# A change to a kernel

A Trainium2 kernel in raw Bass. Each change is traced through the code before it is run; then its result is given, and at the end why.

## The inputs

From the reference program:

~~~python
D_MODEL = 1024
BATCH = 1
SEQ = 512
DEPTH = 1
DEC_BATCH = 1
DEC_SEQ = 32
PAST_LEN = 256
CHUNK = 64
N_META = 16
ROPE_THETA = 500000.0
EPS = 1e-6
QBLOCK = 128
A_HEADS = 8
A_NOPE = 64
A_ROPE = 32
A_V = 64
A_QRANK = 256
A_KVRANK = 128
A_SCALE = (A_NOPE + A_ROPE) ** -0.5
B_HEADS = 8
B_HEAD_DIM = 64
B_ROT = B_HEAD_DIM // 4
B_SCALE = B_HEAD_DIM ** -0.5
IDX_HEADS = 8
IDX_DIM = 64
IDX_ROT = IDX_DIM // 4
IDX_TOPK = 256
IDX_W_SCALE = (IDX_HEADS * IDX_DIM) ** -0.5
PEER_HEADS = 8
PEER_DKEY = 128
N_KEYS = 128
N_EXPERTS = N_KEYS * N_KEYS
PEER_TOPK = 16
PEER_BLOCK = 256
IN_SPLITS = (A_QRANK, A_KVRANK, A_ROPE, B_HEADS * B_HEAD_DIM, B_HEAD_DIM, B_HEAD_DIM,
             IDX_HEADS * IDX_DIM, IDX_HEADS, IDX_DIM, D_MODEL, D_MODEL)
IN_COLS = A_QRANK + A_KVRANK + A_ROPE + B_HEADS * B_HEAD_DIM + 2 * B_HEAD_DIM + IDX_HEADS * IDX_DIM + IDX_HEADS + IDX_DIM + 2 * D_MODEL
kernel_name = 'hybrid_mla_dsa_peer_stream_step'
~~~

The reference program's inputs, by name, type and shape:

~~~text
x_prompt: float32 [1, 512, 1024]
x_sample: float32 [1, 32, 1024]
cache_a_latent: float32 [1, 1, 256, 128]
cache_a_kpe: float32 [1, 1, 256, 32]
cache_b_k: float32 [1, 1, 256, 64]
cache_b_v: float32 [1, 1, 256, 64]
cache_b_idx_k: float32 [1, 1, 256, 64]
meta_tokens: float32 [16, 1024]
ln1_g: float32 [1, 1024]
w_in: float32 [1, 1024, 3688]
a_q_norm_g: float32 [1, 256]
a_kv_norm_g: float32 [1, 128]
a_w_uq: float32 [1, 256, 768]
a_w_ukv: float32 [1, 128, 1024]
a_qk_g: float32 [1, 2, 96]
b_qk_g: float32 [1, 2, 64]
w_o_a: float32 [1, 512, 1024]
w_o_b: float32 [1, 512, 1024]
w_out: float32 [1, 1024, 1024]
ln2_g: float32 [1, 1024]
peer_wq: float32 [1, 1024, 1024]
peer_subkeys: float32 [1, 8, 2, 128, 64]
peer_u: float32 [1, 16384, 1024]
peer_v: float32 [1, 16384, 1024]
~~~

## The kernel

This version passes the check below. Parts that the changes do not touch are left out, as marked.

~~~python
import numpy as np
import concourse.bass as bass
from concourse import mybir
F32 = mybir.dt.float32
F32R = mybir.dt.float32r
BF16 = mybir.dt.bfloat16
U32 = mybir.dt.uint32
ALU = mybir.AluOpType
ACT = mybir.ActivationFunctionType
AX_X = mybir.AxisListType.X
P = 128
D = 1024
DC = D // P
SEQ, DEC, META, PAST = 512, 32, 16, 256
# ... lines 15 to 24 left out
H = 8
NOPE, ROPE, AV = 64, 32, 64
AQK = NOPE + ROPE
QRANK, KVRANK = 256, 128
HD = 64
# ... lines 30 to 41 left out
COLS = C_IW + H
PJ = COLS // 4
assert PJ * 4 == COLS and PJ <= 512
NKEY = 128
PH = 8
TOPE = 16
# ... lines 48 to 93 left out
def project(nc, io, m, sem):
    pl = Plan(nc, m.free)
# ... lines 96 to 106 left out
    pl = Plan(nc, m.ring + 2 * 4 * H * DEC)
# ... lines 108 to 119 left out
    ident = m.ident
# ... lines 121 to 128 left out
    with psum("ps_x", [P, DC, P]) as ps_x, psum("ps_pj", [P, 2, 512]) as ps_pj, \
# ... lines 130 to 135 left out
        s_step = sem("a_step")
# ... lines 137 to 155 left out
        s_qk = sem("a_qk")
# ... lines 157 to 169 left out
        before = {6: 5, 4: 6, 0: 4}
# ... lines 171 to 173 left out
        def _(sp):
            sp.dma_start(x2[0][0:DEC, :], io.x_sample[:, :]).then_inc(s_x[0], 16)
            sp.dma_start(x2[0][DEC:DEC + META, :], io.meta_tokens[:, :]).then_inc(s_x[0], 16)
            sp.dma_start(latc[:, :], io.lat_t[:, :]).then_inc(s_early, 16)
            sp.dma_start(w_ukv[:, :], io.w_ukv[:, :]).then_inc(s_early, 16)
            sp.dma_start(ln1[:, :], io.ln1[:, :]).then_inc(s_early, 16)
            sp.dma_start(gains[:, :], io.gains[:, :]).then_inc(s_early, 16)
            sp.dma_start(kpec[:, :, :], io.cache_kpe[:, :].rearrange("(a p) r -> p a r", p=P)).then_inc(s_early, 16)
            for c in range(4):
                sp.dma_start(w_tok[:, c, :, :], io.w_tok[c, :, :, :]).then_inc(s_win[c], 16)
            sp.dma_start(tabs[:, :, :], io.tabs[:, :, :]).then_inc(s_small, 16)
            sp.dma_start(qg[:, :], io.q_gain[:, :]).then_inc(s_small, 16)
            sp.dma_start(w_uq[:, :, :], io.w_uq[:, :, :]).then_inc(s_small, 16)
            sp.dma_start(x2[1][:, :], io.x_prompt[0:P, :]).then_inc(s_x[1], 16)
            for n, t in enumerate(FIRST):
                sp.wait_ge(s_norm, n + 1)
                buf = pr[n]
                for dst, c0, w in OUT_COLS:
# ... lines 192 to 194 left out
                    else:
                        sp.dma_start(io.new_s[dst][:, :], buf[0:DEC, c0:c0 + w]).then_inc(s_out[n], 16)
                        sp.dma_start(io.new_p[dst][0:META, :],
                                     buf[DEC:DEC + META, c0:c0 + w]).then_inc(s_out[n], 16)
            sp.wait_ge(s_out[0], 16 * 5 * 2)
            sp.wait_ge(s_out[1], 16 * 5)
        @block.gpsimd
        def _(pool):
            nc.gpsimd.memset(ident[:, :], 0.0).then_inc(s_ident, 1)
# ... lines 204 to 207 left out
        def _(act):
            act.dma_start(m.bik_at(KCACHE, PAST)[0:HD], io.bk_t[:, :]).then_inc(s_cache, 16)
            act.dma_start(m.bik_at(KCACHE, PAST)[HD:P], io.ik_t[:, :]).then_inc(s_cache, 16)
            for a in range(2):
                act.dma_start(m.vb_of(5 + a), io.cache_bv[P * a:P * (a + 1), :]).then_inc(s_cache, 16)
# ... lines 213 to 221 left out
            def tr_out(key):
                t, kind, g = key
# ... lines 224 to 250 left out
            def mm_out(t, kind):
                r = rows_of(t) if t < NT else P
                for j in range(2):
                    act.wait_ge(s_mm, mm_index[(t, kind, j)] + 1)
# ... lines 255 to 260 left out
                    else:
# ... lines 262 to 265 left out
                        nc.scalar.copy(m.va_of(t)[0:r, 4 * j:4 * j + 4, :], kv[:, :, NOPE:]).then_inc(s_mmc, 1)
# ... lines 267 to 303 left out
        def _(dve):
# ... lines 305 to 310 left out
            def x_scale(t):
                r, n = rows_of(t), nth[t]
                dve.wait_ge(s_x[n], 16 if t < 4 else 32)
                if n:
                    dve.wait_ge(s_xT, DC * n)
                step(v.tensor_tensor_reduce(out=xs[0:r, :], in0=x2[n][0:r, :], in1=x2[n][0:r, :],
                                            scale=1.0, scalar=0.0, op0=ALU.mult, op1=ALU.add,
                                            accum_out=stx[0:r, 0:1]), s_step)
                v.tensor_scalar(stx[:, 1:2], stx[:, 0:1], 1.0 / D, EPS, ALU.mult, ALU.add).then_inc(s_ms_x, 1)
                dve.wait_ge(s_rt_x, n + 1)
                step(v.reciprocal(stx[:, 3:4], stx[:, 2:3]), s_step)
                step(v.tensor_scalar(xs[0:r, :], x2[n][0:r, :], stx[0:r, 3:4], None, ALU.mult), s_xs)
# ... lines 323 to 387 left out
            def qk_norm(t):
# ... lines 389 to 419 left out
                if new:
                    tab = tabs[0:r, t, :]
                    rotate(q[:, :, NOPE:], tab[:, 0:ROPE], tab[:, ROPE:2 * ROPE], H, ROPE // 2).then_inc(s_qk, 1)
# ... lines 423 to 437 left out
        def _(pe):
            def x_transposes(t):
# ... lines 440 to 443 left out
                for c in range(DC):
                    nc.tensor.transpose(ps_x[:, c, 0:r], xs[0:r, P * c:P * (c + 1)],
                                        ident[0:r, 0:r]).then_inc(s_xT, 1)
# ... lines 447 to 458 left out
            def turn(key):
                t, kind, g = key
# ... lines 461 to 471 left out
                else:
                    pe.wait_ge(s_qk, turn_of[t] + 1)
# ... lines 474 to 519 left out
GROUP = 32
# ... lines 521 to 528 left out
KEEP = 32
# ... lines 530 to 532 left out
WRING = 4
UNITS = 3 * H
U = 2
PASSES = [(0, 1), (2,), (3,), (4,)]
NP = len(PASSES)
CHUNKS = 3 * DC + DC + 1 + PH + 2
# ... lines 539 to 546 left out
def first_block(i):
    return BLOCKS.index((i, 0))
# ... lines 549 to 564 left out
def ticks_at(b):
    p = b // SLOTS + 1
    if p >= NP:
# ... lines 568 to 571 left out
def places(nc, m):
    pl = Plan(nc, m.mid)
    m.buf_q = pl("bufq", [P, H, P])
    m.buf_b = pl("bufb", [P, H, P])
    m.free = pl.at
# ... lines 577 to 583 stand in the diff
    m.rel = pl("rel", [P, 2, KPROMPT])
    m.logit = pl("logit", [P, 2, KPROMPT])
    m.prob = pl("prob", [P, 2, KPROMPT])
    m.prob_t = pl("probT", [P, 2, 4, P])
    m.early = pl("early", [P, H, META])
    m.early_t = pl("earlyT", [P, P])
    m.best = pl("best", [P, 8])
    m.mx = pl("mx", [P, 2, 2])
    m.total = pl("total", [P, 2, H])
# ... lines 593 to 600 stand in the diff
    m.inv_n = pl("invn", [P, NSUMS])
    m.wch = [pl(f"wch{i}", [P, D]) for i in range(WRING)]
    m.sc = pl("sc", [P, GROUPS, PH2, 2, NKEY])
# ... lines 604 to 636 left out
    m.wide_mt = first("widemt", [P, DC, P + DEC])
    m.wide_sg = first("widesg", [P, 2, DC, P + DEC])
    assert first.at <= m.late
    first = Plan(nc, m.late)
    m.qh0 = first("qh0", [P, PH, DEC])
    m.sc0 = first("sc0", [P, 1, PH2, 2, NKEY])
    m.wide_h = first("wideh", [P, DC, P + DEC + META])
    m.key0 = first("key0", [P, 2, D])
    assert first.at <= m.cached, (first.at, m.cached)
def stream(nc, io, m, sem):
    vm, bias_a, bias_b, buf_q, buf_b, buf_h = m.vm, m.bias_a, m.bias_b, m.buf_q, m.buf_b, m.buf_h
    oab, qh, score = m.oab, m.qh, m.score
    rel, logit, prob = ([x[:, a, :] for a in range(2)] for x in (m.rel, m.logit, m.prob))
    prob_t = [m.prob_t[:, a, :, :] for a in range(2)]
    ln1, qg, px, pst, inv_n = m.ln1, m.qg, m.px, m.pst, m.inv_n
# ... lines 652 to 657 stand in the diff
    sq = m.rel[:, :, :].rearrange("p a k -> p (a k)")
    spin = m.logit[:, :, :].rearrange("p a k -> p (a k)")
    cq = m.prob[:, 0, 0:2 * P].rearrange("p (a k) -> p a k", a=2)
# ... lines 661 to 663 left out
    early, early_t, best, mx, total, inv, sg, part = m.early, m.early_t, m.best, m.mx, m.total, m.inv, m.sg, m.part
    xb, hrows, st, wch, sc, work, cand, top, val = m.xb, m.hrows, m.st, m.wch, m.sc, m.work, m.cand, m.top, m.val
# ... lines 666 to 669 left out
    qh0, sc0, wide_h, key0 = m.qh0, m.sc0, m.wide_h, m.key0
    hot = cand[:, :, :].rearrange("p h (i j) -> p (h i) j", i=TOPE)
    ident = m.ident
# ... lines 673 to 698 left out
    def keys(i):
        return META + P * (tile(i) + 1) if tile(i) < 4 else PAST + DEC
    def chunks(i):
        if tile(i) < 4:
            return [(META + P * j, P, j) for j in range(tile(i) + 1)]
        return [(0, P, 5), (P, P, 6), (PAST, DEC, 4)]
    def value(kind, h, r, j):
        return m.va_of(j)[0:r, h, :] if kind == "mla" else m.vb_of(j)[0:r, :]
# ... lines 707 to 711 left out
    def scored(i, u):
        q, nk = queries(i), keys(i)
# ... lines 714 to 719 stand in the diff
        q, nk = queries(i), keys(i)
        x = buf[0:q, 0:nk]
# ... lines 722 to 724 left out
    def heads_at(i):
        if i:
            return ps_f[:, 0:2, :].rearrange("p x (c k) -> p x c k", c=4)
        return ps_f[:, 2, 0:2 * 4 * DEC].rearrange("p (x c k) -> p x c k", x=2, c=4)
    def rows_at(i, c):
        return ps_f[:, c // 4, P * (c % 4):P * (c % 4) + P] if i else ps_f[:, 2, DEC * c:DEC * (c + 1)]
# ... lines 731 to 738 left out
    G_AT, Z_AT, O_AT, LN_AT, Q_AT = 0, 2 * DC, 3 * DC, 4 * DC, 4 * DC + 1
    ASKED = [PH2 * a + b for b in range(PH2) for a in range(GROUPS)]
# ... lines 741 to 748 stand in the diff
    def loads_of(p, j):
        return place[(p, j)] // WRING + 1
    def uses_of(p, j):
        n = place[(p, j)]
        return sum((j < K_AT and j != LN_AT) or j >= J_AT for _, j in loads[n % WRING:n + 1:WRING])
    def gate_at(p, k):
        n = 6 * len(PASSES[p])
        j, r = divmod(k, n)
        return (j, 0 if r == n // 3 else 1) if 0 <= j < DC and r in (n // 3, 2 * n // 3) else None
    def tanh_at(p, k):
        n = 6 * len(PASSES[p])
        j, r = divmod(k, n)
        return j if 0 <= j < DC and r == 2 * n // 3 + 1 else None
    psum = lambda name, shape: nc.psum_tensor(name, shape, F32)
    with psum("ps_h", [P, D]) as ps_h, psum("ps_v", [P, QD]) as ps_v, \
            psum("ps_f", [P, 5, 512]) as ps_f, nc.Block() as block:
# ... lines 765 to 770 stand in the diff
        s_xsn = sem("s_xsn")
        s_xt = sem("s_xt")
        s_ht = sem("s_ht")
# ... lines 774 to 785 left out
        s_pairc = sem("s_pairc")
        s_qk = sem("s_qk")
        s_qkt = sem("s_qkt")
        s_qkc = sem("s_qkc")
        s_new = sem("s_new")
        s_vm = sem("s_vm")
        s_x = [sem(f"s_x{a}") for a in range(2)]
        s_wl = [sem(f"s_wl{i}") for i in range(WRING)]
        s_wu = [sem(f"s_wu{i}") for i in range(WRING)]
        s_step = sem("s_step")
# ... lines 796 to 809 left out
        s_ot = sem("s_ot")
        s_otc = sem("s_otc")
        s_sig = sem("s_sig")
# ... lines 813 to 822 left out
        s_sc = sem("s_sc")
# ... lines 824 to 829 left out
        s_h = sem("s_h")
        s_xc = sem("s_xc")
# ... lines 832 to 841 left out
        def _(sp):
            def load(p, j, src, n=D):
                if place[(p, j)] >= WRING:
                    p0, j0 = loads[place[(p, j)] - WRING]
                    if j0 == LN_AT:
                        sp.wait_ge(s_xs, PASSES[p0][-1] + 1)
                    elif K_AT <= j0 < J_AT:
                        sp.wait_ge(s_key, blocks_through(p0) + 1)
                    else:
                        sp.wait_ge(s_wu[slot_of(p0, j0)], uses_of(p0, j0))
                sp.dma_start(wch[slot_of(p, j)][:, 0:n], src).then_inc(s_wl[slot_of(p, j)], 16)
            def load_gate(p, n):
                j, a = divmod(n, 2)
                load(p, G_AT + n, io.w_gate[DC * a + j, :, :, :].rearrange("p c k -> p (c k)"))
            def load_x(i):
                t = tile(i)
                if i >= 2:
                    sp.wait_ge(s_xc, first_block(i - 1))
                if t < 4:
                    sp.dma_start(xb[i % 2][:, :], io.x_prompt[P * t:P * (t + 1), :]).then_inc(s_x[i % 2], 16)
                else:
                    sp.dma_start(xb[i % 2][0:DEC, :], io.x_sample[:, :]).then_inc(s_x[i % 2], 16)
            for p, members in enumerate(PASSES):
                if p:
                    i, = members
                    t = tile(i)
                    sp.wait_ge(s_key, blocks_through(p - 1) + 1)
                    sp.dma_start(xin, io.x_prompt[P * t:P * (t + 1), :]).then_inc(s_xin, 16)
                    sp.wait_ge(s_av, 2 * H * i)
                    sp.dma_start(gains, io.gains[:, :]).then_inc(s_gt, 16)
# ... lines 872 to 895 stand in the diff
                for n in range(PH):
                    load(p, Q_AT + n, io.peer_wq[ASKED[n], :, :, :].rearrange("p c k -> p (c k)"))
                if p:
                    for r in range(2):
                        load(p, K_AT + r, io.keyb[r, :, :])
            for a in range(2):
                sp.wait_ge(s_out[a], 16 * GROUPS * ((NB + 1 - a) // 2))
            sp.wait_ge(s_new, 16 * 5 * (NP - 1))
        @block.gpsimd
        def _(pool):
# ... lines 906 to 911 stand in the diff
                    pool.wait_ge(s_pick, k // TOPE + 1)
                elif k == 0:
# ... lines 914 to 919 left out
                at = bass.IndirectOffsetOnAxis(ap=index[:, n % 2, k:k + 1].bitcast(U32), axis=0)
                pool.indirect_dma_start(rows[c % RING][:, :, :].rearrange("p a d -> p (a d)"), None,
# ... lines 922 to 937 stand in the diff
                    cols, deep = (512, 2) if c < 3 else (COLS - 3 * 512, DC)
                    w = use(p, J_AT + j)[:, 0:cols * deep].rearrange("p (c k) -> p c k", c=deep)
                    for b in range(deep):
                        k = 2 * (j % 4) + b
                        ins = nc.tensor.matmul(ps_f[:, 2 + c % 2, 0:cols], buf_h[:, k, :], w[:, b, :],
                                               start=(k == 0), stop=(k == DC - 1))
                    ins.then_inc(s_wu[slot_of(p, J_AT + j)], 1)
            def turn_latents(i):
                pe.wait_ge(s_latn, i - 1)
                for j, src in enumerate((pr[:, 0:P], pr[:, P:2 * P], pr[:, C_KV:C_KPE])):
                    ins = nc.tensor.transpose(ps_f[:, 4, P * j:P * (j + 1)], src, ident[:, :])
                ins.then_inc(s_lt, 1)
            def up(p, i):
                pe.wait_ge(s_ltc, i - 1)
                pe.wait_ge(s_prq, 4 * (i - 1))
                w = [use(p, U_AT + k) for k in range(2)]
                for j in range(2):
                    for k in range(2):
                        ins = nc.tensor.matmul(ps_f[:, 2 + j, 0:4 * AQK], cq[:, k, :], w[k][:, 4 * AQK * j:4 * AQK * (j + 1)],
# ... lines 957 to 962 stand in the diff
                ins.then_inc(s_wu[slot_of(p, V_AT)], 1)
            def turn_pairs(i):
                pe.wait_ge(s_norm, i - 1)
                pe.wait_ge(s_upc, 4 * (i - 1))
                for g in range(3):
                    for j, n in enumerate(range(4 * g, 4 * g + 4) if g < 2 else [H]):
                        ins = nc.tensor.transpose(ps_f[:, g, P * j:P * (j + 1)],
                                                  pr[:, C_B + 2 * HD * n:C_B + 2 * HD * (n + 1)], ident[:, :])
                    ins.then_inc(s_pair, 1)
            def turn_heads(i):
                pe.wait_ge(s_qk, i - 1)
                for bank, src, g in ((3, qf, 0), (4, qf, 1), (0, kf, 0), (1, kf, 1)):
                    if bank < 2:
                        pe.wait_ge(s_pairc, 3 * (i - 2) + bank + 1)
# ... lines 977 to 979 left out
            def scores(i, u):
                kind, h = unit(u)
                q, nk = queries(i), keys(i)
                if u == 0 and i >= 2:
                    pe.wait_ge(s_pairc, 3 * (i - 1))
# ... lines 985 to 1019 left out
            def turn_early(i, u):
# ... lines 1021 to 1023 left out
                nc.tensor.transpose(turned()[:, 0, :], early[:, :, :].rearrange("p h k -> p (h k)"),
                                    ident[:, :]).then_inc(s_pmt, 1)
            def values_early(i, u):
                e = earlies(i, u)
                pe.wait_ge(s_pmc, e + 1)
                nc.tensor.matmul(ps_f[:, 4, :], early_t[:, :], vm[:, e % 2, :], start=False, stop=True).then_inc(s_ave, 1)
            def values(i, u):
                kind, h = unit(u)
# ... lines 1032 to 1034 left out
                if h == 0:
# ... lines 1036 to 1038 left out
                    if i == 1 and kind == "mla":
                        pe.wait_ge(s_vm, 16 * 2 * H)
# ... lines 1041 to 1048 left out
            def turn_out(i):
                q = queries(i)
                pe.wait_ge(s_o, 2 * i + 2)
                for x in range(2):
                    for c in range(4):
                        ins = nc.tensor.transpose(heads_at(i)[:, x, c, 0:q], heads_of(i)[0:q, x, P * c:P * (c + 1)],
                                                  ident[0:q, 0:q])
                    ins.then_inc(s_ot, 1)
            def use(p, j):
                pe.wait_ge(s_wl[slot_of(p, j)], 16 * loads_of(p, j))
                return wch[slot_of(p, j)]
            def gate(p, j, a):
                n = width_of(p)
                if a == 0:
                    if DC * p + j:
                        pe.wait_ge(s_sig, DC * p + j)
                w = use(p, G_AT + 2 * j + a)[:, :].rearrange("p (c k) -> p c k", c=DC)
                for k in range(DC):
# ... lines 1067 to 1077 stand in the diff
                w = use(p, Z_AT + j)[:, :].rearrange("p (x c k) -> p x c k", x=2, c=4)
                for x in range(2):
                    for k in range(4):
                        ins = nc.tensor.matmul(blended(p, j)[:, x, :], w[:, x, k, :], ot_of(p)[:, x, k, 0:n],
                                               start=(k == 0), stop=(k == 3))
                ins.then_inc(s_wu[slot_of(p, Z_AT + j)], 1)
            def out(p, k):
                pe.wait_ge(s_mt, DC * (p + 1))
                w = use(p, O_AT + k)
# ... lines 1087 to 1095 left out
                ins.then_inc(s_wu[slot_of(p, O_AT + k)], 1)
# ... lines 1097 to 1104 left out
            def ask(p, n):
# ... lines 1106 to 1114 left out
                ins.then_inc(s_wu[slot_of(p, Q_AT + n)], 1)
            def key_scores(p, i, g, heads=range(PH2)):
                pe.wait_ge(s_qc, PH * p + GROUPS * (heads[-1] + 1))
                if heads[0]:
                    pe.wait_ge(s_sc, 1)
                if p:
                    w = [use(p, K_AT + r)[:, :].rearrange("p (h k) -> p h k", h=4) for r in range(2)]
                else:
                    pe.wait_ge(s_key0, 32)
# ... lines 1124 to 1131 left out
            def front(p):
                at, members = Ticks(p), PASSES[p]
                def due(k, lag, low=0):
                    w = (k - lag) // U
                    u = w % UNITS
                    return (members[w // UNITS], u) if k >= lag and (k - lag) % U == 0 and w < at.units and u >= low else None
                for k in range(-at.base, at.all):
                    x, i = k + START, members[0]
# ... lines 1140 to 1145 stand in the diff
                            turn_latents(i)
                        if x == 16:
                            up(p, i)
# ... lines 1149 to 1156 left out
                    if (x := due(k, 6, H)) and x[0] and x[1] % H == H - 1:
                        values_early(*x)
                    if x := due(k, 0):
# ... lines 1160 to 1167 stand in the diff
                    if at.mix <= k < at.mix + DC:
                        blend(p, k - at.mix)
# ... lines 1170 to 1172 left out
                    if k == at.rows:
                        for i in members:
# ... lines 1175 to 1179 left out
                    if k == at.key or k == at.key + 1:
                        for i in members:
# ... lines 1182 to 1185 left out
            def spread(n):
                i, g = BLOCKS[n]
                here = slice(GROUP * g, GROUP * (g + 1))
# ... lines 1189 to 1196 left out
                ins.then_inc(s_h, 1)
            def residual(n):
# ... lines 1199 to 1206 left out
                ins.then_inc(s_xc, 1)
# ... lines 1208 to 1217 left out
            for b in range(NCOL + LAG):
                if b % SLOTS == 0 and b // SLOTS + 1 < NP:
# ... lines 1220 to 1224 left out
                if b < NCOL:
                    for _ in range(ticks_at(b)):
                        next(ahead)
                    n = b // SG
                    if b % SG == SG - 1 and n + 1 < NB:
# ... lines 1230 to 1237 stand in the diff
                    act.wait_ge(s_mt, DC * p)
                last_w = J_AT + min(4 * c + 3, 12)
                act.wait_ge(s_wu[slot_of(p, last_w)], uses_of(p, last_w))
# ... lines 1241 to 1245 left out
            def latents_out(i):
                act.wait_ge(s_lt, i - 1)
                for j in range(2):
# ... lines 1249 to 1255 stand in the diff
                                   ps_f[:, 2 + j, 0:4 * AQK].rearrange("p (h c) -> p h c", h=4)).then_inc(s_upc, 1)
                for j in range(2):
                    kv = ps_f[:, j, :].rearrange("p (h c) -> p h c", h=4)
                    nc.scalar.copy(kf[:, 4 * j:4 * j + 4, 0:NOPE], kv[:, :, 0:NOPE])
                    nc.scalar.copy(m.va_of(tile(i))[:, 4 * j:4 * j + 4, :], kv[:, :, NOPE:]).then_inc(s_upc, 1)
# ... lines 1261 to 1263 left out
            def pairs_out(p, i):
                last_w = O_AT + DC - 1
                act.wait_ge(s_wu[slot_of(p - 1, last_w)], uses_of(p - 1, last_w))
                for g in range(3):
                    act.wait_ge(s_pair, 3 * (i - 2) + g + 1)
                    if g < 2:
                        nc.scalar.copy(buf_b[:, 4 * g:4 * g + 4, :],
                                       ps_f[:, g, :].rearrange("p (j k) -> p j k", j=4)).then_inc(s_pairc, 1)
                    else:
                        nc.scalar.copy(m.bik_at(META + P * tile(i), P), ps_f[:, 2, 0:P]).then_inc(s_pairc, 1)
            def heads_made(p, i):
                last_w = Z_AT + DC - 1
                act.wait_ge(s_wu[slot_of(p - 1, last_w)], uses_of(p - 1, last_w))
# ... lines 1277 to 1288 left out
            def exponential(i, u):
                kind, h = unit(u)
# ... lines 1291 to 1298 left out
                nc.scalar.activation(prob[a % 2][0:q, 0:nk], logit[a % 2][0:q, 0:nk], ACT.Exp,
                                     bias=mx[0:q, a % 2, 1:2], scale=A_SCALE if x == 0 else B_SCALE,
                                     accum_out=total[0:q, x, h:h + 1]).then_inc(s_prob, 1)
            def turned_out(i, u):
# ... lines 1303 to 1308 left out
                if i:
# ... lines 1310 to 1313 left out
                    nc.scalar.copy(early[:, u % H, :], prob[a % 2][:, 0:META]).then_inc(s_pm, 1)
# ... lines 1315 to 1325 left out
            def heads_out(p, i):
                q = queries(i)
                for x in range(2):
                    act.wait_ge(s_ot, 2 * i + (x + 1 if i else 2))
                    nc.scalar.copy(ot_of(p)[:, x, :, at_of(i)], heads_at(i)[:, x, :, 0:q]).then_inc(s_otc, 1)
# ... lines 1331 to 1339 stand in the diff
            def columns(p, i):
                q = queries(i)
                for j in range(2):
# ... lines 1343 to 1345 left out
                    else:
                        src = ps_f[:, 2, 4 * DEC * j:4 * DEC * (j + 1)].rearrange("p (c k) -> p c k", c=4)
                    nc.scalar.copy(h_of(p)[:, 4 * j:4 * j + 4, at_of(i)], src).then_inc(s_h2, 1)
            def asked(p, n):
                act.wait_ge(s_wu[slot_of(p, Q_AT + n)], uses_of(p, Q_AT + n))
# ... lines 1351 to 1353 left out
            def scores_out(i, g):
# ... lines 1355 to 1358 left out
                nc.scalar.copy(sc_of(i)[:, g, :, :, :].rearrange("p h a k -> p (h a k)"), ps_f[:, key_bank(i, g), :]
                               ).then_inc(s_sc, 1)
            def first_scores_out(h):
                act.wait_ge(s_key, h + 1)
                nc.scalar.copy(sc0[:, 0, h, :, :].rearrange("p a k -> p (a k)"),
                               ps_f[:, key_bank(0, 0), 2 * NKEY * h:2 * NKEY * (h + 1)]).then_inc(s_sc, 1)
            def front(p):
                at, members = Ticks(p), PASSES[p]
                def due(k, lag, low=0, high=UNITS):
                    w = (k - lag) // U
                    u = w % UNITS
                    here = k >= lag and (k - lag) % U == 0 and w < at.units and low <= u < high
                    return (members[w // UNITS], u) if here else None
                for k in range(-at.base, at.all):
                    x, i = k + START, members[0]
# ... lines 1374 to 1379 stand in the diff
                            root_latents(i)
                        if x == 14:
# ... lines 1382 to 1393 left out
                        turned_out(*x)
                    if x := due(k, 2, H):
# ... lines 1396 to 1403 stand in the diff
                    if k == at.res:
                        for i in members:
                            root(i)
                    if k == at.rows + 1:
                        for i in members:
# ... lines 1409 to 1415 left out
                    if k == at.key + 1 or k == at.key + 2:
                        for i in members:
# ... lines 1418 to 1427 left out
            def diagonals(c):
                s = c % KEEP
                act.wait_ge(s_arg, c // 2 + 1)
                nc.scalar.activation(tan[:, s:s + 2], arg[:, s:s + 2], ACT.Tanh, scale=TANH).then_inc(s_tan, 1)
                act.wait_ge(s_tan, c // 2 + 1)
                for j in range(2):
                    nc.scalar.activation(weight[:, s + j:s + j + 1], tan[:, s + j:s + j + 1], ACT.Identity,
                                         scale=lead[:, s + j:s + j + 1], bias=lead[:, s + j:s + j + 1]).then_inc(s_w, 1)
                for j in range(2):
# ... lines 1437 to 1439 left out
                    nc.scalar.activation(diag[:, (c + j) % DRING, :], sel[:, :], ACT.Copy,
                                         scale=weight[:, s + j:s + j + 1]).then_inc(s_diag, 1)
            def block_out(n):
# ... lines 1443 to 1447 left out
                act.wait_ge(s_yo, n + 1)
                t = tile(i)
# ... lines 1450 to 1462 stand in the diff
                first_softmax(h)
            for b in range(NCOL + LAG):
                if b % SLOTS == 0 and b // SLOTS + 1 < NP:
# ... lines 1466 to 1475 left out
                    block_out(b // SG - 1)
        @block.vector
# ... lines 1478 to 1500 stand in the diff
                for n, (lo, hi) in enumerate(((0, C_KV), (C_KV, C_KPE))):
                    step(v.tensor_tensor_reduce(out=sq[:, lo:hi], in0=pr[:, lo:hi], in1=pr[:, lo:hi], scale=1.0, scalar=0.0,
                                                op0=ALU.mult, op1=ALU.add, accum_out=pst[:, 0, n:n + 1]), s_step)
# ... lines 1504 to 1512 left out
            def pair_sums(i):
                dve.wait_ge(s_prq, 4 * (i - 1))
                v.tensor_tensor_reduce(out=sq[:, C_KPE:C_B], in0=pr[:, C_KPE:C_B], in1=pr[:, C_KPE:C_B], scale=1.0, scalar=0.0,
# ... lines 1516 to 1593 left out
            def logits(i, u):
                kind, h = unit(u)
# ... lines 1596 to 1604 left out
                step(v.tensor_tensor_reduce(out=shaped(i, logit[a % 2]), in0=scored(i, u), in1=bias, scale=1.0, scalar=NEG,
                                            op0=ALU.add, op1=ALU.max, accum_out=mx[0:q, a % 2, 0:1]), s_logit)
                v.tensor_scalar(mx[0:q, a % 2, 1:2], mx[0:q, a % 2, 0:1],
                                -(A_SCALE if kind == "mla" else B_SCALE), None, ALU.mult).then_inc(s_max, 1)
            def normalise(i, u):
                kind, _ = unit(u)
                q, x = queries(i), 0 if kind == "mla" else 1
# ... lines 1612 to 1616 left out
                if i >= 2:
                    dve.wait_ge(s_ot, 2 * i)
                step(v.tensor_tensor(heads_of(i)[0:q, x, :].rearrange("p (h c) -> p h c", h=H),
                                     ps_f[0:q, 4, :].rearrange("p (h c) -> p h c", h=H),
# ... lines 1621 to 1627 stand in the diff
                step(v.tensor_tensor(mt_of(p)[:, j, 0:n], part[:, 0, 0:n], part[:, 1, 0:n], ALU.add), s_mt)
            def residual(p, i):
                q = queries(i)
                x, sums = xb[i % 2], st[:, i % 2, :]
                dve.wait_ge(s_x[i % 2], 16 * (i // 2 + 1))
                if i >= 2:
                    dve.wait_ge(s_h, first_block(i - 1))
                last_w = O_AT + DC - 1
                dve.wait_ge(s_wu[slot_of(p, last_w)], uses_of(p, last_w))
# ... lines 1637 to 1646 left out
                v.tensor_scalar(sums[:, 1:2], sums[:, 0:1], 1.0 / D, EPS, ALU.mult, ALU.add).then_inc(s_ms, 1)
# ... lines 1648 to 1655 left out
            def front(p):
                at, members = Ticks(p), PASSES[p]
                def due(k, lag, low=0, high=UNITS):
                    w = (k - lag) // U
                    u = w % UNITS
                    here = k >= lag and (k - lag) % U == 0 and w < at.units and low <= u < high
                    return (members[w // UNITS], u) if here else None
                for k in range(-at.base, at.all):
                    x, i = k + START, members[0]
                    if k < 0:
                        if x == 2:
                            x_sum(i)
                        if x == 4:
# ... lines 1669 to 1674 stand in the diff
                            latent_norm(i)
                        if x == 16:
                            pair_sums(i)
# ... lines 1678 to 1719 left out
            def choose(n, part_no):
                i, g = BLOCKS[n]
                if part_no < 4:
                    h, a = part_no // 2, part_no % 2
                    if part_no == 0:
                        dve.wait_ge(s_sc, n + 2)
# ... lines 1726 to 1760 left out
            def first_choose(h):
                here = slice(TOPE * h, TOPE * (h + 1))
                dve.wait_ge(s_sc, h + 1)
# ... lines 1764 to 1789 left out
            def dot(c):
                n, k = c // SG, c % SG
                if k == 0:
                    dve.wait_ge(s_h, n + 1)
                dve.wait_ge(s_uv[c % RING], 16 * (c // RING + 1))
                u = rows[c % RING][:, 0, :]
                v.tensor_tensor_reduce(out=u, in0=u, in1=ps_h[:, :], scale=1.0, scalar=0.0, op0=ALU.mult, op1=ALU.add,
                                       accum_out=dots[:, c % KEEP:c % KEEP + 1]).then_inc(s_dot, 1)
# ... lines 1798 to 1832 left out
def hybrid_step(nc, io):
    m = Names()
    m.end = 229344
    pl = Plan(nc, BASE)
    m.ident = pl("ident", [P, P])
# ... lines 1838 to 1846 left out
    pl = Plan(nc, m.cached)
# ... lines 1848 to 1862 left out
    def va_of(t):
        return va[:, t, :, :] if t < 4 else va_c[:, t - 4, :, :]
    def vb_of(t):
# ... lines 1866 to 1871 stand in the diff
def rotary_tables():
    pos = np.concatenate([META + np.arange(SEQ), PAST + np.arange(DEC), np.arange(META)]).astype(np.float32)
# ... lines 1874 to 1883 left out
def lay_out(x):
# ... lines 1885 to 1897 left out
    w_o = np.stack([rows(a["w_o_a"][0]), rows(a["w_o_b"][0])])
    subkeys = a["peer_subkeys"][0]
    keyb = np.zeros((PH, 2, HD, 2, NKEY), np.float32)
# ... lines 1901 to 1930 left out
    io = Names()
# ... lines 1932 to 1936 left out
        io.__dict__[name] = t
# ... lines 1938 to 1940 left out
    io.y_prompt, io.y_sample = outs["y_prompt"], outs["y_sample"]
    io.new_p = [outs[f"new_p_{i}"] for i in range(5)]
    io.new_s = [outs[f"new_s_{i}"] for i in range(5)]
# ... lines 1944 to 1947 left out
~~~

## The check

Each version is built for the chip and then run in the instruction-level simulator with its race detector on. The run must end, and the outputs must be finite and agree with the reference within bounds. A version can fail by a data race, a semaphore race, a deadlock, NaN or inf, wrong values, a read of memory that it has not written, or a refusal by the build. The simulator fills memory that was never written with NaN and refuses most reads of bytes that still belong to an earlier tile.

## Change 1, to the kernel above

~~~diff
--- before.py
+++ after.py
@@ -577,7 +577,8 @@
     m.vm = pl("vm", [P, 2, H * AV])
     m.bias_a = pl("biasA", [P, KPROMPT])
     m.bias_b = pl("biasB", [P, KPROMPT])
-    m.buf_h = pl("bufh", [P, DC, P])
+    m.trio = pl("trio", [P, 3, D])
+    m.buf_h = m.trio[:, 0, :].rearrange("p (c k) -> p c k", c=DC)
     m.oab = pl("oab", [P, 2, H * AV])
     m.qh = pl("qh", [P, PH, P])
     m.score = pl("score", [P, KPROMPT])
@@ -593,8 +594,8 @@
     m.inv = pl("inv", [P, H])
     m.sg = pl("sg", [P, 2, DC, P])
     m.part = pl("part", [P, 2, P + DEC])
-    m.xb = [pl(f"xb{i}", [P, D]) for i in range(2)]
-    m.hrows = [pl(f"hrows{i}", [P, D]) for i in range(2)]
+    m.xb = [m.trio[:, 2, :], pl("xb1", [P, D])]
+    m.hrows = [m.trio[:, 1, :], pl("hrows1", [P, D])]
     m.st = pl("st", [P, 2, 4])
     m.px = pl("px", [P, 4])
     m.pst = pl("pst", [P, 3, NSUMS])
@@ -652,6 +653,8 @@
     pr = m.sg[:, :, :, :].rearrange("p a j k -> p (a j k)")[:, 0:COLS]
     pairs = pr[:, C_B:C_BV].rearrange("p (n k) -> p n k", n=NPAIR)
     xin = m.qh[:, :, :].rearrange("p h k -> p (h k)")
+    trio = m.trio[:, :, :].rearrange("p i (c k) -> p i c k", c=DC)
+    stage = m.qh[:, :, :].rearrange("p (s a i) k -> p s a (i k)", s=2, a=2)
     junk = m.oab[:, :, :].rearrange("p x c -> p (x c)")
     qf = junk[:, 0:H * AQK].rearrange("p (h c) -> p h c", h=H)
     kf = xin[:, 0:H * AQK].rearrange("p (h c) -> p h c", h=H)
@@ -714,6 +717,12 @@
         if wide(i):
             return ps_f[0:q, 0:2, 0:nk // 2]
         return ps_f[0:q, u % 2, 0:nk]
+    def raw(i, early=False):
+        return xin if not early else hrows[0] if i == 3 else xb[0]
+    def column_rows(i, early=False):
+        return trio[:, i - 2 if early else 0, :, :]
+    def nth_x(i, early=False):
+        return i - 1 if early or i == 2 else i + 1
     def earlies(i, u):
         return 2 * (i - 1) + (u - H) // H
     def shaped(i, buf):
@@ -741,8 +750,9 @@
     K_AT = Q_AT + PH
     J_AT = CHUNKS
     U_AT, V_AT = J_AT + 13, J_AT + 15
-    loads = [(p, j) for p in range(NP)
-             for j in (list(range(J_AT, V_AT + 1)) + list(range(CHUNKS)) if p else range(K_AT))]
+    loads = [(0, j) for j in range(K_AT)]
+    loads += [(p, j) for p in range(1, NP)
+              for j in list(range(J_AT, V_AT + 1)) + list(range(G_AT if p == 1 else Z_AT, CHUNKS))]
     place = {x: n for n, x in enumerate(loads)}
     def slot_of(p, j):
         return place[(p, j)] % WRING
@@ -765,6 +775,10 @@
         s_zero = sem("s_zero")
         s_key0 = sem("s_key0")
         s_xin = sem("s_xin")
+        s_xe = [sem(f"s_xe{a}") for a in range(2)]
+        s_half = sem("s_half")
+        s_keep = [sem(f"s_keep{a}") for a in range(2)]
+        s_sgl = sem("s_sgl")
         s_gt = sem("s_gt")
         s_msx = sem("s_msx")
         s_rtx = sem("s_rtx")
@@ -872,24 +886,59 @@
                     sp.dma_start(tab, io.tabs[:, t, :]).then_inc(s_gt, 16)
                     for n in range(13):
                         load(p, J_AT + n, io.w_row[n, :, :])
+                        if p == 1 and n == WRING - 1:
+                            sp.wait_ge(s_h, 1)
+                            sp.dma_start(raw(3, True), io.x_prompt[P * 2:P * 3, :]).then_inc(s_xe[0], 16)
+                            sp.wait_ge(s_xc, 1)
+                            sp.dma_start(raw(4, True), io.x_prompt[P * 3:P * 4, :]).then_inc(s_xe[1], 16)
                     for k in range(2):
                         load(p, U_AT + k, io.w_uq[:, k, :], H * AQK)
                     load(p, V_AT, io.w_ukv[:, :])
                     for n in range(WRING):
-                        load_gate(p, n)
+                        if p == 1:
+                            load_gate(p, n)
+                        else:
+                            load(p, Z_AT + n, io.w_o[n, :, :])
                     sp.wait_ge(s_norm, p)
                     for dst, c0, w in OUT_COLS:
                         sp.dma_start(io.new_p[dst][META + P * t:META + P * (t + 1), :], pr[:, c0:c0 + w]).then_inc(s_new, 16)
-                    load_x(i)
+                    if p >= 2:
+                        sp.wait_ge(s_new, 16 * 5 * p)
+                        sp.wait_ge(s_pairc, 3 * p)
+                        sp.wait_ge(s_qk, p)
+                        for a in range(2):
+                            sp.wait_ge(s_keep[a], 8 * DC)
+                        sp.dma_start(sg[:, :, :, :], io.keep_g[p - 2, :, :, :, :]).then_inc(s_sgl, 16)
+                        load_x(i)
                 else:
                     for n in range(WRING):
                         load_gate(p, n)
                     for i in members:
                         load_x(i)
-                for n in range(WRING, 2 * DC):
-                    load_gate(p, n)
-                for j in range(DC):
-                    load(p, Z_AT + j, io.w_o[j, :, :])
+                    for r in range(2):
+                        sp.dma_start(key0[:, r, :], io.keyb[r, :, :]).then_inc(s_key0, 16)
+                if p == 0:
+                    for n in range(WRING, 2 * DC):
+                        load_gate(p, n)
+                    for j in range(DC):
+                        load(p, Z_AT + j, io.w_o[j, :, :])
+                if p == 1:
+                    for n in range(WRING, 2 * DC + DC):
+                        if n < 2 * DC:
+                            load_gate(p, n)
+                        else:
+                            load(p, Z_AT + n - 2 * DC, io.w_o[n - 2 * DC, :, :])
+                        if n % 2 == 1 and (n - 5) // 2 < DC:
+                            j = (n - 5) // 2
+                            sp.wait_ge(s_sig, DC * p + j + 1)
+                            sp.dma_start(io.keep_g[:, :, :, j, :].rearrange("i p a k -> p a i k"),
+                                         stage[:, j % 2, :, :].rearrange("p a (i k) -> p a i k", i=2)).then_inc(s_keep[j % 2], 16)
+                        if n == 2 * DC + WRING - 1:
+                            sp.wait_ge(s_wu[slot_of(p, G_AT + 2 * DC - 1)], uses_of(p, G_AT + 2 * DC - 1))
+                            load_x(members[0])
+                if p >= 2:
+                    for j in range(WRING, DC):
+                        load(p, Z_AT + j, io.w_o[j, :, :])
                 for k in range(DC):
                     load(p, O_AT + k, io.w_out[k, :, :])
                 load(p, LN_AT, io.ln2[:, :])
@@ -906,6 +955,11 @@
             nc.gpsimd.memset(vm[:, :, :], 0.0).then_inc(s_zero, 1)
             nc.gpsimd.iota(num[:, :], [[1, TOPE]], base=0, channel_multiplier=0,
                            allow_small_or_imprecise_dtypes=True).then_inc(s_num, 1)
+            pool.wait_ge(s_zero, 1)
+            for h in range(H):
+                here, cols = slice(META * h, META * (h + 1)), slice(AV * h, AV * (h + 1))
+                pool.dma_start(vm[here, 0, cols], m.va_of(4)[DEC:DEC + META, h, :]).then_inc(s_vm, 16)
+                pool.dma_start(vm[here, 1, cols], m.vb_of(4)[DEC:DEC + META, :]).then_inc(s_vm, 16)
             for c in range(NCOL):
                 n, k = c // SG, c % SG
                 if n == 0 and k in (0, TOPE):
@@ -922,16 +976,20 @@
                                         io.peer_uv[:, :], at).then_inc(s_uv[c % RING], 16)
         @block.tensor
         def _(pe):
-            def turn_x(i):
-                pe.wait_ge(s_xsn, i - 1)
-                pe.wait_ge(s_sc, first_block(i) + 1)
+            def turn_x(i, early=False):
+                x = nth_x(i, early)
+                pe.wait_ge(s_xsn, x)
+                if early:
+                    pe.wait_ge(s_ht, 2 * (x - 1))
+                else:
+                    pe.wait_ge(s_sc, first_block(i) + 1)
                 for c in range(DC):
-                    ins = nc.tensor.transpose(rows_at(i, c), xin[:, P * c:P * (c + 1)], ident[:, :])
+                    ins = nc.tensor.transpose(rows_at(i, c), raw(i, early)[:, P * c:P * (c + 1)], ident[:, :])
                     if c % 4 == 3:
                         ins.then_inc(s_xt, 1)
             def projection(p, i, c, n):
                 if n == 0:
-                    pe.wait_ge(s_ht, 2 * (i - 1))
+                    pe.wait_ge(s_ht, 2 * nth_x(i))
                     if c >= 2:
                         pe.wait_ge(s_prq, 4 * (i - 2) + c - 1)
                 for j in (4 * c + 2 * n, 4 * c + 2 * n + 1) if c < 3 else (12,):
@@ -957,6 +1015,8 @@
                                                start=(k == 0), stop=(k == 1))
                         if j == 1:
                             ins.then_inc(s_wu[slot_of(p, U_AT + k)], 1)
+                if p == 1:
+                    pe.wait_ge(s_ht, 2 * nth_x(4, True))
                 w = use(p, V_AT)
                 for j in range(2):
                     ins = nc.tensor.matmul(ps_f[:, j, :], lat, w[:, 512 * j:512 * (j + 1)], start=True, stop=True)
@@ -1067,11 +1127,23 @@
                     ins = nc.tensor.matmul(gated(p)[:, a, :], w[:, k, :], h_of(p)[:, k, 0:n],
                                            start=(k == 0), stop=(k == DC - 1))
                 ins.then_inc(s_wu[slot_of(p, G_AT + 2 * j + a)], 1)
+            def gates_of_three(j, a):
+                if a == 0:
+                    if j == 0:
+                        pe.wait_ge(s_ht, 2 * nth_x(4, True))
+                    pe.wait_ge(s_sig, DC + j)
+                else:
+                    pe.wait_ge(s_half, j + 1)
+                w = use(1, G_AT + 2 * j + a)[:, :].rearrange("p (c k) -> p c k", c=DC)
+                for k in range(DC):
+                    ins = nc.tensor.matmul(ps_f[:, 3, 0:3 * P].rearrange("p (i k) -> p i k", i=3), w[:, k, :],
+                                           trio[:, :, k, :], start=(k == 0), stop=(k == DC - 1))
+                ins.then_inc(s_wu[slot_of(1, G_AT + 2 * j + a)], 1)
             def blend(p, j):
                 n = width_of(p)
                 if j == 0:
                     pe.wait_ge(s_otc, 2 * (PASSES[p][-1] + 1))
-                if j == 1:
+                if j == 1 and p < 2:
                     pe.wait_ge(s_sig, DC * (p + 1))
                 if j >= 2:
                     pe.wait_ge(s_mt, DC * p + j - 1)
@@ -1140,6 +1212,8 @@
                     if k < 0:
                         if x == 5:
                             turn_x(i)
+                        if p == 1 and x in (8, 11):
+                            turn_x(i + (x - 5) // 3, True)
                         if 7 <= x < 14:
                             projection(p, i, (x - 7) // 2, (x - 7) % 2)
                         if x == 13:
@@ -1160,8 +1234,10 @@
                         scores(*x)
                     if x := due(k, 3, H):
                         turn(*x)
-                    if x := gate_at(p, k):
+                    if p == 0 and (x := gate_at(p, k)):
                         gate(p, *x)
+                    if p == 1 and (x := gate_at(p, k)):
+                        gates_of_three(*x)
                     if k == at.turn:
                         for i in members:
                             turn_out(i)
@@ -1230,8 +1306,8 @@
                         spread(n + 1)
         @block.scalar
         def _(act):
-            def root_x(i):
-                act.wait_ge(s_msx, i - 1)
+            def root_x(i, early=False):
+                act.wait_ge(s_msx, nth_x(i, early))
                 nc.scalar.activation(px[:, 2:3], px[:, 1:2], ACT.Sqrt).then_inc(s_rtx, 1)
             def projected(p, i, c):
                 if c == 0:
@@ -1249,7 +1325,7 @@
                     nc.scalar.activation(cq[:, j, :], ps_f[:, 4, P * j:P * (j + 1)], ACT.Copy, scale=qg[:, j:j + 1])
                 nc.scalar.copy(lat, ps_f[:, 4, 2 * P:3 * P]).then_inc(s_ltc, 1)
             def up_out(p, i):
-                act.wait_ge(s_xt, 2 * (i - 1))
+                act.wait_ge(s_xt, 2 * nth_x(i))
                 act.wait_ge(s_wu[slot_of(p, V_AT)], uses_of(p, V_AT))
                 for j in range(2):
                     nc.scalar.copy(qf[:, 4 * j:4 * j + 4, :],
@@ -1331,9 +1407,16 @@
             def tanh_gates(p, j):
                 last_w = G_AT + 2 * j + 1
                 act.wait_ge(s_wu[slot_of(p, last_w)], uses_of(p, last_w))
-                if j == 0 and p:
-                    act.wait_ge(s_new, 16 * 5 * p)
                 nc.scalar.activation(sg_of(p)[:, :, j, 0:width_of(p)], gated(p), ACT.Tanh, scale=0.5).then_inc(s_sig, 1)
+            def tanh_of_three(j, a):
+                last_w = G_AT + 2 * j + a
+                act.wait_ge(s_wu[slot_of(1, last_w)], uses_of(1, last_w))
+                if j == 0 and a == 0:
+                    act.wait_ge(s_new, 16 * 5)
+                if j >= 2 and a == 0:
+                    act.wait_ge(s_keep[j % 2], 16 * (j // 2))
+                nc.scalar.activation(sg[:, a, j, :], ps_f[:, 3, 0:P], ACT.Tanh, scale=0.5)
+                nc.scalar.activation(stage[:, j % 2, a, :], ps_f[:, 3, P:3 * P], ACT.Tanh, scale=0.5).then_inc(s_sig if a else s_half, 1)
             def root(i):
                 act.wait_ge(s_ms, i + 1)
                 nc.scalar.activation(st[:, i % 2, 2:3], st[:, i % 2, 1:2], ACT.Sqrt).then_inc(s_rt, 1)
@@ -1374,6 +1457,8 @@
                     if k < 0:
                         if x == 3:
                             root_x(i)
+                        if p == 1 and x in (6, 9):
+                            root_x(i + (x - 3) // 3, True)
                         if x in (9, 11, 13, 15):
                             projected(p, i, (x - 9) // 2)
                         if x == 11:
@@ -1396,8 +1481,10 @@
                         exponential(*x)
                     if x := due(k, 1, 0, H):
                         relu(*x)
-                    if (x := tanh_at(p, k)) is not None:
+                    if p == 0 and (x := tanh_at(p, k)) is not None:
                         tanh_gates(p, x)
+                    if p == 1 and (x := gate_at(p, k - 1)):
+                        tanh_of_three(*x)
                     if k == at.turn + 1:
                         for i in members:
                             heads_out(p, i)
@@ -1450,13 +1537,6 @@
                 for a in range(GROUPS):
                     dst = io.y_prompt[P * t + GROUP * g:P * t + GROUP * (g + 1), :] if t < 4 else io.y_sample[:, :]
                     act.dma_start(dst[:, QD * a:QD * (a + 1)], yo[GROUP * a:GROUP * (a + 1), n % 2, :]).then_inc(s_out[n % 2], 16)
-            act.wait_ge(s_zero, 1)
-            for h in range(H):
-                here, cols = slice(META * h, META * (h + 1)), slice(AV * h, AV * (h + 1))
-                act.dma_start(vm[here, 0, cols], m.va_of(4)[DEC:DEC + META, h, :]).then_inc(s_vm, 16)
-                act.dma_start(vm[here, 1, cols], m.vb_of(4)[DEC:DEC + META, :]).then_inc(s_vm, 16)
-            for r in range(2):
-                act.dma_start(key0[:, r, :], io.keyb[r, :, :]).then_inc(s_key0, 16)
             for _ in front(0):
                 pass
             for h in range(PH2):
@@ -1478,23 +1558,29 @@
         def _(dve):
             step = Chain(dve)
             v = nc.vector
-            def x_sum(i):
-                dve.wait_ge(s_xin, 16 * (i - 1))
-                dve.wait_ge(s_ot, 2 * i)
-                step(v.tensor_tensor_reduce(out=junk, in0=xin, in1=xin, scale=1.0, scalar=0.0, op0=ALU.mult, op1=ALU.add,
-                                            accum_out=px[:, 0:1]), s_step)
+            def x_sum(i, early=False):
+                if early:
+                    dve.wait_ge(s_xe[i - 3], 16)
+                else:
+                    dve.wait_ge(s_xin, 16 * (i - 1))
+                if not early:
+                    dve.wait_ge(s_ot, 2 * i)
+                step(v.tensor_tensor_reduce(out=junk, in0=raw(i, early), in1=raw(i, early), scale=1.0, scalar=0.0, op0=ALU.mult,
+                                            op1=ALU.add, accum_out=px[:, 0:1]), s_step)
                 v.tensor_scalar(px[:, 1:2], px[:, 0:1], 1.0 / D, EPS, ALU.mult, ALU.add).then_inc(s_msx, 1)
-            def x_scale(i):
-                dve.wait_ge(s_rtx, i - 1)
+            def x_scale(i, early=False):
+                dve.wait_ge(s_rtx, nth_x(i, early))
                 step(v.reciprocal(px[:, 3:4], px[:, 2:3]), s_step)
-                step(v.tensor_scalar(xin, xin, px[:, 3:4], None, ALU.mult), s_xsn)
-            def x_columns(p, i):
+                step(v.tensor_scalar(raw(i, early), raw(i, early), px[:, 3:4], None, ALU.mult), s_xsn)
+            def x_columns(p, i, early=False):
                 if p >= 2:
                     last_w = Q_AT + PH - 1
                     dve.wait_ge(s_wu[slot_of(p - 1, last_w)], uses_of(p - 1, last_w))
+                if early:
+                    dve.wait_ge(s_xt, 2 * nth_x(i, early))
                 for j in range(2):
-                    dve.wait_ge(s_xt, 2 * (i - 2) + j + 1)
-                    v.tensor_tensor(buf_h[:, 4 * j:4 * j + 4, :], ps_f[:, j, :].rearrange("p (c k) -> p c k", c=4),
+                    dve.wait_ge(s_xt, 2 * nth_x(i, early) - 1 + j)
+                    v.tensor_tensor(column_rows(i, early)[:, 4 * j:4 * j + 4, :], ps_f[:, j, :].rearrange("p (c k) -> p c k", c=4),
                                     last(ln1[:, 4 * j:4 * j + 4], P), ALU.mult).then_inc(s_ht, 1)
             def latent_sums(i):
                 dve.wait_ge(s_prq, 4 * (i - 2) + 1)
@@ -1621,7 +1707,10 @@
                                      last(inv[0:q, :], AV), ALU.mult), s_o)
             def merged(p, j):
                 n = width_of(p)
-                dve.wait_ge(s_sig, DC * p + j + 1)
+                if p < 2:
+                    dve.wait_ge(s_sig, DC * p + j + 1)
+                else:
+                    dve.wait_ge(s_sgl, 16 * (p - 1))
                 dve.wait_ge(s_wu[slot_of(p, Z_AT + j)], uses_of(p, Z_AT + j))
                 step(v.scalar_tensor_tensor(out=part[:, :, 0:n], in0=sg_of(p)[:, :, j, 0:n], scalar=1.0,
                                             in1=blended(p, j), op0=ALU.add, op1=ALU.mult), s_step)
@@ -1669,6 +1758,12 @@
                             x_scale(i)
                         if x == 6:
                             x_columns(p, i)
+                        if p == 1 and x in (5, 8):
+                            x_sum(i + (x - 2) // 3, True)
+                        if p == 1 and x in (7, 10):
+                            x_scale(i + (x - 4) // 3, True)
+                        if p == 1 and x in (9, 12):
+                            x_columns(p, i + (x - 6) // 3, True)
                         if x == 10:
                             latent_sums(i)
                         if x == 12:
@@ -1866,6 +1961,7 @@
         return vb[:, t, :] if t < 4 else vb_c[:, t - 4, :]
     m.kt_of, m.bik_of, m.kt_at, m.bik_at, m.va_of, m.vb_of = kt_of, bik_of, kt_at, bik_at, va_of, vb_of
     sem = nc.alloc_semaphore
+    io.keep_g = nc.dram_tensor("keep_g", (2, P, 2, DC, P), F32, kind="Internal").ap()
     places(nc, m)
     project(nc, io, m, sem)
     stream(nc, io, m, sem)
~~~

### Trace

1. Hunks in order.
   - `places`: `trio` [P,3,D]; `buf_h`, `hrows[0]` and `xb[0]` become its rows 0, 1 and 2.
   - `stream`: views `trio` and `stage`. `stage` is a view of `m.qh`, as `xin` is. Helpers `raw`, `column_rows`, `nth_x`.
   - `loads`: pass 1 keeps the gate chunks, passes 2 and 3 start at `Z_AT`.
   - Semaphores `s_xe`, `s_half`, `s_keep`, `s_sgl`.
   - SP: early x loads, `key0` loads, `keep_g` stores and `sg` reloads.
   - Pool: takes the `vm` DMAs from ACT.
   - PE: early `turn_x`, `gates_of_three` in bank 3, new or changed waits in `projection`, `up`, `blend`.
   - ACT: early `root_x`, `tanh_of_three`; old DMAs removed.
   - DVE: early `x_sum`, `x_scale`, `x_columns`; `merged` waits `s_sgl` for p >= 2.
   - `hybrid_step`: DRAM `keep_g` (2,P,2,DC,P).

2. Space. `trio` is 12,288 bytes per partition and replaces three tiles of 4,096, so the sum is unchanged. Offsets between `oab` and the old `xb0` move. The start of the `first` overlay is left out, so its overlap with the moved rows cannot be judged.

3. Early counts. `nth_x` gives item 2 -> 1, early 3 -> 2, early 4 -> 3, item 3 -> 4, item 4 -> 5. DVE runs sums at x = 2, 5, 8, scales at 4, 7, 10 and columns at 6, 9, 12. ACT roots run at 3, 6, 9. PE turns run at 5, 8, 11. For x == 8, `(x - 2) // 3` = 2 gives item 4; for x == 5 it gives item 3. The values of `s_msx`, `s_rtx` and `s_xsn` rise 1, 2, 3 and then 4, 5. This closes.

4. Does an early turn overwrite PSUM still being read? Early item 3 waits `s_ht` >= 2, item 4 waits >= 4. These are the completed `x_columns` of the item before. `up` writes banks 0 and 1 only after `s_ht` >= 6. In `x_columns`, the output for item 3 is `trio` row 1, the same bytes as `raw(3, True)`. The wait `s_xt` >= 4 covers all eight transposes before that write. For item 4, >= 6 does the same.

5. Are the raw rows free when loaded? `hrows[0]` is loaded after `s_h` >= 1 (spread of block 0), `xb[0]` after `s_xc` >= 1 (residual of block 0). Blocks of item 1 use index 1. SP sits at the `s_xc` wait before issuing `J_AT + 4`, which PE needs at x = 9. Whether PE issues residual 0 before that tick depends on `ticks_at` and the loop lines left out, so no deadlock can be claimed.

6. Gates. In pass 1, n = 6, so a = 0 falls at k = 6j+2 and a = 1 at 6j+4; ACT follows one tick later. The output is 384 fp32 columns of bank 3, which fits 512. PE j=0,a=0 waits `s_sig` >= 8; a=1 waits `s_half` >= 1; j=1 waits `s_sig` >= 9. After j=7, `s_sig` is 16. `blend(1,1)` asks 16. For p >= 2, `merged` asks `s_sgl` 16, then 32. `sg` is first written after `s_new` >= 80. This closes for the printed waits.

7. SP in pass 1. n runs 4 to 23. The store of j = (n-5)//2 is issued at n = 5, 7, ..., 19 for j = 0 to 7. At n = 5 it waits `s_sig` >= 9, and gates 0 and 1 are already loaded. At n = 15, j = 5 needs gates 10 and 11, present. At n = 19, `load_x(2)` waits for gate 15, which is the last reader of `trio` row 2; then j = 7 waits `s_sig` >= 16. No cycle here.

8. Reuse of `stage`. Half s is written by ACT for j = s, s+2, s+4, s+6. ACT waits `s_keep[j % 2]` >= 16*(j//2): j=2 asks 16, j=6 and j=7 ask 48. So the fourth store on each semaphore, which brings it to 64, is not covered by any ACT wait. Who writes those bytes next?

9. `stage` covers all 1,024 columns of `m.qh`: half 0 is heads 0 to 3, half 1 heads 4 to 7. Pass 1 goes on to `ask`/`asked`, and the queries are kept in `qh` for `key_scores`. The printed wait in `asked` is `act.wait_ge(s_wu[slot_of(p, Q_AT + n)], ...)`. Its other lines are left out but unchanged, so they cannot name the new `s_keep`. The writing line itself is among them. A second writer is fully printed: in pass 2, `sp.dma_start(xin, io.x_prompt[...])` writes the same 4,096 bytes per partition.

10. Is that second write ordered after the stores of j = 6 and 7? Before it SP waits only `s_key` >= `blocks_through(p - 1) + 1`. The line `sp.wait_ge(s_keep[a], 8 * DC)` comes later in pass 2, after the thirteen row loads, the three others, the `Z_AT` loads and the output stores. It protects the DRAM read of `keep_g`, not `qh`. `s_key` descends from PE and ACT work, none of which observed `s_keep` at 64.

11. Does some other chain cover it? The `Q_AT` loads are issued by SP after the stores and are awaited through `s_wl`. That proves their own completion. The DMA page of the Trainium skill says that completion is not FIFO per issuing engine, and names the full count of a DMA's own semaphore as the ordering an author has. It also says that within one queue of one SDMA engine a later completed descriptor implies that earlier ones finished reading. With 128-partition transfers over all engines that could make the overwrite harmless on silicon. It is no semaphore edge, however; whether the race detector credits it is not shown.

12. `s_keep` sharing: store j+2 is issued only after ACT's tanh for j+2, which waited for store j. No two stores mix on one semaphore, so there is no semaphore race.

13. `keep_g` round trip: both semaphores at 64 precede the first read in pass 2. Index p-2 = 0 holds `trio` row 1, item 3; index 1 holds item 4. Shapes match `sg`.

14. The `sg` reload overwrites `pr` after `s_new` >= 80p, `s_pairc` >= 3p and `s_qk` >= p. Copies of the B values and of the index weights are in lines left out, so this stays open. Pool's `vm` DMAs wait `s_zero` and target memset bytes; PE still waits `s_vm` 256. `key0` still reaches 32.

15. Weighing. Counts, PSUM reuse and values agree. The weak place is the last pair of stores from `stage`: they read `m.qh` with no wait for 64 before `xin`, and apparently the pass 1 queries, are written there. The pair is missing its edge on every schedule, so a data race is the likeliest failure. A pass remains possible if same-queue read order is credited. A stall at `s_xc` ranks behind.

Verdict before the run: it fails with a data race (chance of passing: 42 in 100).

### Result

The version passed the check. It also gave the right result on a Trainium2 chip.

## Why change 1 passed

A near version failed with a semaphore race:

~~~text
SemaphoreRace: Activation (I-9754) waits for semaphore $140 s_keep >= 16, which can be met by SP (I-960) (incremented it to 16) and also by SP (I-966) (incremented it to 32): on hardware the wait may pass after either.
~~~

From that version to this one:

~~~diff
--- before.py
+++ after.py
@@ -778,5 +778,5 @@
         s_xe = [sem(f"s_xe{a}") for a in range(2)]
         s_half = sem("s_half")
-        s_keep = sem("s_keep")
+        s_keep = [sem(f"s_keep{a}") for a in range(2)]
         s_sgl = sem("s_sgl")
         s_gt = sem("s_gt")
@@ -907,5 +907,6 @@
                         sp.wait_ge(s_pairc, 3 * p)
                         sp.wait_ge(s_qk, p)
-                        sp.wait_ge(s_keep, 16 * DC)
+                        for a in range(2):
+                            sp.wait_ge(s_keep[a], 8 * DC)
                         sp.dma_start(sg[:, :, :, :], io.keep_g[p - 2, :, :, :, :]).then_inc(s_sgl, 16)
                         load_x(i)
@@ -932,5 +933,5 @@
                             sp.wait_ge(s_sig, DC * p + j + 1)
                             sp.dma_start(io.keep_g[:, :, :, j, :].rearrange("i p a k -> p a i k"),
-                                         stage[:, j % 2, :, :].rearrange("p a (i k) -> p a i k", i=2)).then_inc(s_keep, 16)
+                                         stage[:, j % 2, :, :].rearrange("p a (i k) -> p a i k", i=2)).then_inc(s_keep[j % 2], 16)
                         if n == 2 * DC + WRING - 1:
                             sp.wait_ge(s_wu[slot_of(p, G_AT + 2 * DC - 1)], uses_of(p, G_AT + 2 * DC - 1))
@@ -1414,5 +1415,5 @@
                     act.wait_ge(s_new, 16 * 5)
                 if j >= 2 and a == 0:
-                    act.wait_ge(s_keep, 16 * (j - 1))
+                    act.wait_ge(s_keep[j % 2], 16 * (j // 2))
                 nc.scalar.activation(sg[:, a, j, :], ps_f[:, 3, 0:P], ACT.Tanh, scale=0.5)
                 nc.scalar.activation(stage[:, j % 2, a, :], ps_f[:, 3, P:3 * P], ACT.Tanh, scale=0.5).then_inc(s_sig if a else s_half, 1)
~~~

The riskiest place is the double-buffered `stage`. ACT refills half `j % 2`, so it must know that store j-2 has ended.

In the near version both halves counted on one `s_keep`. For j = 2, ACT waited `16 * (j - 1)` = 16. SP issues store 1 after `s_sig` >= 10, which tanh j = 1 supplies, so stores 0 and 1 could both be in flight before that wait. The message names the wait >= 16 and SP increments to 16 and 32. I-960 and I-966 are likely stores 0 and 1.

Now `s_keep[j % 2]` with `16 * (j // 2)` counts one half only. Store 2 needs `s_sig` >= 11, hence tanh 2, which follows the wait. So only store 0 can meet `s_keep[0] >= 16`. The DMA page of the Trainium skill gives the rule: two DMAs in flight sharing a semaphore can pass a wait early, so one semaphore per in-flight slot.

The last two stores are awaited only before the `sg` reload. The next writes to those bytes follow later SP loads or are an SP DMA. The same page says a later completed descriptor on one queue of one DMA engine implies earlier ones finished reading. That likely explains the pass; no message confirms it.

The trace in hindsight. Step 15 and the verdict went wrong. Steps 9 to 11 are true as written: the later work did not observe `s_keep` at 64, and step 11 cites the read-order rule and leaves open whether the detector credits it. Step 15 calls the edge missing "on every schedule" and concludes from this that a data race is the likeliest failure, as if only that semaphore could order the read. The stores and the `Q_AT` loads are 128-partition SP DMAs, `use` waits the loads' `s_wl`, and `asked` waits `s_wu`. The `xin` load is issued by SP later still, after `s_key`. Those lines point to protection for overwriting bytes that a store reads, though the body of `ask` and the writing line of `asked` are left out; step 15 gave this too little weight.

Step 12 closed the real risk correctly but in two sentences, without the counts.

Step 7 has the order at n = 19 reversed. The `n % 2 == 1` branch stands first, so SP waits `s_sig` >= 16 and issues store 7, then waits for gate 15 and calls `load_x(members[0])`. There is still no cycle.

The passing version still lacks the direct wait that the trace named; the run reported no race there.

To carry over. When DMAs drain a two-half staging buffer, check for each wait that every DMA on its semaphore which it does not count is ordered after the wait or after the increments that it counts; one semaphore per half makes this easier to show. Before calling a final source reuse unordered, check whether a later DMA on the same queue and engines has completed, which by the DMA page covers the earlier read.
